# A change to a kernel

A Trainium2 kernel in raw Bass. Each change is traced through the code before it is run; then its result is given, and at the end why.

## The inputs

From the reference program:

~~~python
D_MODEL = 2048
BATCH = 1
SEQ = 256
DEPTH = 1
CTX_LEN = 256
GRID_W = 64
HEAD_DIM = 128
DA_HEADS = 8
DA_HALF = HEAD_DIM // 2
MLA_HEADS = 8
MLA_NOPE = 128
MLA_ROPE = 64
MLA_V = 128
Q_RANK = 384
KV_RANK = 256
ROPE_DIM = 64
ROPE_BASE = 10000.0
D_FF = 5632
CONV_W = 3
N_MOD = 6
EPS = 1e-6
Q_BLOCK = 128
DA_WIDTH = DA_HEADS * HEAD_DIM
MLA_WIDTH = MLA_HEADS * MLA_V
MIX_WIDTH = DA_WIDTH + MLA_WIDTH
MLA_QK = MLA_NOPE + MLA_ROPE
IN_WIDTH = 3 * DA_WIDTH + Q_RANK + KV_RANK + MLA_ROPE
DA_SCALE = 1.0 / math.sqrt(DA_HALF)
MLA_SCALE = 1.0 / math.sqrt(MLA_QK)
DEPTH_2 = 2
DN_QK_HEADS = 8
DN_V_HEADS = 16
DN_DK = 128
DN_DV = 128
DN_CONV = 4
DN_CHUNK = 64
SW_HEADS = 8
SW_PATTERNS = ((128, 1), (512, 4), (2048, 16))
SW_GROUPS = 3
SW_BLOCK = 128
ROPE_THETA = 500000.0
ROPE_DIM_2 = HEAD_DIM // 4
SC_WIDTH = 3072
SC_CONV = 3
A_Q = DN_QK_HEADS * DN_DK
A_K = DN_QK_HEADS * DN_DK
A_V = DN_V_HEADS * DN_DV
A_Z = A_V
B_Q = SW_GROUPS * SW_HEADS * HEAD_DIM
B_Z = B_V
def setup_inputs(seed=0):
    out = dict(first_inputs(seed))
    for name, value in second_inputs(seed + 1).items():
        if name != "x":
            out[name + "_2"] = value
    return out
def setup_inputs(seed=0):
    import zlib
    import numpy as np
    out = dict(_drawn_inputs(seed))
    spreads = {}
    factors = {'norm1_w': 4.827,
     'q_norm_w': 8.0,
     'kv_norm_w': 8.0,
     'lambda_q1': 4.41,
     'lambda_q2': 64.0,
     'lambda_k2': 3.883,
     'subln_w': 3.724,
     'conv_b': 8.0,
     'norm2_w': 4.902}
    for name, (base, spread) in spreads.items():
        noise = np.random.default_rng([zlib.crc32(name.encode()), seed]).standard_normal(out[name].shape)
        drawn = base * np.exp(spread * noise) if base else spread * noise
        out[name] = __import__('jax').numpy.asarray(drawn.astype(out[name].dtype))
    for name, factor in factors.items():
        out[name] = (out[name] * factor).astype(out[name].dtype)
    return out
~~~

## The kernel

This version passes the check below. Parts that the changes do not touch are left out, as marked.

~~~python
import math
from contextlib import ExitStack
import numpy as np
import concourse.bass as bass
from concourse import mybir
F32 = mybir.dt.float32
F32R = mybir.dt.float32r
ALU = mybir.AluOpType
ACT = mybir.ActivationFunctionType
AX = mybir.AxisListType.X
P = 128
SEQ = 256
TILES = SEQ // P
D = 2048
KT = D // P
CHUNK = 512
CT = CHUNK // P
GROUP = 4
RING = 4
EPS = 1e-6
HEADS = 8
HD = 128
HALF = HD // 2
DA_W = HEADS * HD
NOPE, ROPE, VD = 128, 64, 128
Q_RANK, KV_RANK = 384, 256
OFF_K, OFF_V, OFF_CQ = DA_W, 2 * DA_W, 3 * DA_W
OFF_CKV = OFF_CQ + Q_RANK
OFF_KR = OFF_CKV + KV_RANK
IN_W = OFF_KR + ROPE
# ... lines 31 to 61 left out
N_PROJ = 40
def k_groups(n_k, n_groups):
    cuts = [n_k * g // n_groups for g in range(n_groups + 1)]
    out = [(a, b - a) for a, b in zip(cuts, cuts[1:])]
    assert all(0 < n <= GROUP for _, n in out)
    return out
class Count:
    def __init__(self, engine, sem):
        self.engine, self.sem, self.n, self.loop_at = engine, sem, 0, None
# ... lines 71 to 73 left out
        i, first, per_turn, start = self.loop_at
# ... lines 75 to 77 left out
    def done(self, instruction):
        self.n += 1
        instruction.then_inc(self.sem, 1)
        if self.loop_at is None:
# ... lines 82 to 92 left out
def at(v, i, step):
    return v if i is None else v + i * step
def build_program(nc, A, out):
    with ExitStack() as ctx:
        sems = {}
        def sem(name):
            if name not in sems:
                sems[name] = ctx.enter_context(nc.semaphore(name))
            return sems[name]
# ... lines 102 to 104 left out
        def place(name, shape, dt=F32, at=None):
            size = (int(np.prod(shape[1:])) * 4 + 31) // 32 * 32
            off = top[0] if at is None else at
            if at is None:
# ... lines 109 to 119 left out
        raw = [place(f"raw{s}", [P, GROUP, CHUNK]) for s in range(RING)]
        w_hi = [place(f"w_hi{s}", [P, GROUP, CHUNK], F32R) for s in range(RING)]
        w_lo = [place(f"w_lo{s}", [P, GROUP, CHUNK], F32R) for s in range(RING)]
        A0 = top[0]
        a_hi = place("a_hi", [P, KT, SEQ], F32R)
        a_lo = place("a_lo", [P, KT, SEQ], F32R)
# ... lines 126 to 140 left out
        condf = place("condf", [P, KT, 2])
# ... lines 142 to 150 left out
        m1 = col[:, pos:pos + 2 * KT].rearrange("p (k j) -> p k j", j=2)
        sh1 = col[:, pos + 2 * KT:pos + 4 * KT].rearrange("p (k j) -> p k j", j=2)
        pos += 4 * KT
# ... lines 154 to 161 left out
        pieces, accs = N_PROJ, 0
        def layer(name, w, chunks, n_k, n_groups, k0=0, both=False):
            nonlocal pieces, accs
            layers[name] = Layer(w, chunks, k_groups(n_k, n_groups), pieces, accs, k0, both)
            pieces, accs = layers[name].p1, layers[name].c1
        layer("wo", A["w_o"][0], 4, KT, 4)
        layer("up0", A["w_up"][0], 12, KT, 4)
        layer("down0", A["w_down"][0], 4, 24, 8, k0=0)
        layer("up1", A["w_up"][0], 10, KT, 4)
        layer("down1", A["w_down"][0], 4, 20, 8, k0=24)
        hyb = A["hyb_w_in_2"][0]
        for name, chunks in HYBRID:
            layer(name, hyb, chunks, KT, 4)
        layer("hout", A["hyb_w_out_2"][0], 4, 24, 8)
        layer("scin", A["sc_w_in_2"][0], 4 * SC_W // CHUNK, KT, 4)
        layer("scout", A["sc_w_out_2"][0], 4, SC_KT, 8)
        def dram(name, shape):
            return nc.dram_tensor(name, shape, F32, kind="Internal").ap()
        MOD = dram("mod_rows", (2, ADA_COLS, CHUNK))
        PROJ = dram("proj", (2 * SEQ, IN_W))
        PQ = dram("proj_q", (SEQ, HEADS * (NOPE + ROPE)))
        PKV = dram("proj_kv", (2 * SEQ, HEADS * (NOPE + VD)))
# ... lines 184 to 192 left out
        def load_piece(sp, L, p, kt, n_k, c_at, ncols=CHUNK, i=None, step=0):
            s = p % RING
            if p >= N_PROJ + RING or i is not None:
                sp.wait_ge(sem("lo_done"), at(p - RING + 1, i, step))
            k = (L.k0 + kt) * P
            sp.dma_start(raw[s][:, 0:n_k, 0:ncols],
                         L.w[k:k + n_k * P, bass.ds(c_at, ncols)].rearrange("(k p) n -> p k n", p=P)
                         ).then_inc(sem(f"landed{s}"), 16)
        def load_chunk(sp, L, n, c_at, ncols=CHUNK, i=None, step=0, skip=0):
            for g, (kt, n_k) in enumerate(L.groups):
                if g >= skip:
                    load_piece(sp, L, L.p0 + n * L.per + g, kt, n_k, c_at, ncols, i, step)
        def split_hi(act, L, n, g, ncols=CHUNK, i=None, step=0):
            p, n_k = L.p0 + n * L.per + g, L.groups[g][1]
            s = p % RING
            act.wait_ge(sem(f"landed{s}"), at(16 * (p // RING + 1 - LAND0[s]), i, step * 16 // RING))
            act.wait_ge(sem("piece_used"), at(p - RING + 1, i, step))
            nc.scalar.activation(w_hi[s][:, 0:n_k, 0:ncols], raw[s][:, 0:n_k, 0:ncols], ACT.Copy
                                 ).then_inc(sem("hi_done"), 1)
        def split_lo(dve, L, n, g, ncols=CHUNK, i=None, step=0):
            p, n_k = L.p0 + n * L.per + g, L.groups[g][1]
            s = p % RING
            dve.wait_ge(sem("hi_done"), at(p + 1, i, step))
            nc.vector.tensor_tensor(w_lo[s][:, 0:n_k, 0:ncols], raw[s][:, 0:n_k, 0:ncols],
                                    w_hi[s][:, 0:n_k, 0:ncols].bitcast(F32), ALU.subtract
                                    ).then_inc(sem("lo_done"), 1)
# ... lines 219 to 228 left out
        def wait_acc_free(pe, c, i=None, cstep=0):
            if c // 2 > 0 or i is not None:
                pe.wait_ge(sem(f"acc_free{c % 2}"), at(c // 2, i, cstep // 2))
        def matmul_chunk(pe, L, n, c, acts, ncols=CHUNK, i=None, step=0, cstep=0, hooks={}):
            for j in range(len(acts)):
                wait_acc_free(pe, c + j, i, cstep)
            for g, (kt0, n_k) in enumerate(L.groups):
# ... lines 236 to 239 left out
                pe.wait_ge(sem("lo_done"), at(p + 1, i, step))
                for k in range(n_k):
                    kt = kt0 + k
                    for j, (hi, lo) in enumerate(acts):
                        for t in range(TILES):
                            o = ps[:, acc_pair(c + j) + t, 0:ncols]
                            h, l = hi(kt, t), lo(kt, t)
                            nc.tensor.matmul(o, h, w_hi[s][:, k, 0:ncols], start=kt == 0, stop=False)
                            nc.tensor.matmul(o, h, w_lo[s][:, k, 0:ncols], start=False, stop=False)
                            last = nc.tensor.matmul(o, l, w_hi[s][:, k, 0:ncols], start=False,
                                                    stop=kt == L.groups[-1][0] + L.groups[-1][1] - 1)
                last.then_inc(sem("piece_used"), 1)
            if "end" in hooks:
                hooks["end"]()
        def chunk_done(eng, L, n, i=None, step=0):
            eng.wait_ge(sem("piece_used"), at(L.p0 + (n + 1) * L.per, i, step))
        def tile_of(buf, first=0):
            return lambda kt, t: buf[:, first + kt, t * P:(t + 1) * P]
        RAW_PROJ = 2
        LAND0 = [N_PROJ // RING - N_PROJ // RAW_PROJ] * RAW_PROJ + [N_PROJ // RING] * (RING - RAW_PROJ)
        N_FIRST = N_ADA * RING
        ADA_RING = 5
        LATE_ORDER = tuple(part * ADA_COLS + c for part in (3, 4, 2) for c in range(ADA_COLS))
        N_LATE = len(LATE_ORDER)
# ... lines 264 to 270 stand in the diff
        BH, BL = B0 + KT * SEQ * 4, B0 + (MIX_KT + KT) * SEQ * 4
        ada_ring = [raw[2], raw[3], place("ada_h", [P, GROUP, CHUNK], at=W0 + 3 * PIECE_BYTES),
                    place("ada_l", [P, GROUP, CHUNK], at=W0 + 7 * PIECE_BYTES), place("ada_b", [P, GROUP, CHUNK], at=BH)]
        ctx_in = [place("ctx_in0", [P, D], at=W0 + 2 * PIECE_BYTES), place("ctx_in1", [P, D], at=W0 + 6 * PIECE_BYTES)]
        put_l = region(BL, X0)
        mrow = [put_l(f"mrow{i}", [P, CHUNK]) for i in range(2)]
        diag_c = put_l("diag_c", [P, TILES, P])
        scol = put_l("scol", [P, CT, 2])
        condr = put_l("condr", [P, KT, 2])
        run = [place(f"run{i}", [P, CHUNK], at=S0 + (2 * TILES + i) * CHUNK * 4) for i in range(2)]
        gate_rows = [place("gate_rows1", [P, CHUNK], at=base), place("gate_rows2", [P, CHUNK], at=W0 + 3 * PIECE_BYTES)]
        z_x = place("z_x", [P, KT, SEQ], at=A0 + KT * SEQ * 4)
        z_c = place("z_c", [P, KT, SEQ], at=B0 + MIX_KT * SEQ * 4)
        def ada_load(sp, n):
            if n >= ADA_RING:
                sp.wait_ge(sem("ada_used"), n - ADA_RING + 1)
            sp.dma_start(ada_ring[n % ADA_RING][:], A["pack_ada"][ADA_ORDER[n // RING], n % RING]
                         ).then_inc(sem(f"ada_in{n % ADA_RING}"), 16)
        def ada_sp(sp):
            sp.dma_start(condr[:], A["pack_cond"]).then_inc(sem("cond_in"), 16)
            ada_load(sp, 0)
            sp.dma_start(X[:, 0, :], A["x"][0, 0:P, :]).then_inc(sem("x_in"), 16)
            sp.dma_start(ident[:], A["const_ident"]).then_inc(sem("cols_in"), 16)
            sp.dma_start(sel2[:], A["const_sel2"]).then_inc(sem("cols_in"), 16)
            sp.dma_start(sel4[:], A["const_sel4"]).then_inc(sem("cols_in"), 16)
            ada_load(sp, 1)
            sp.dma_start(X[:, 1, :], A["x"][0, P:2 * P, :]).then_inc(sem("x_in"), 16)
            sp.dma_start(col[:, 0:N_PACKED], A["pack_cols"]).then_inc(sem("cols_in"), 16)
# ... lines 299 to 305 stand in the diff
                    proj_load(sp, dense_after[n])
        def ada_first(pe, n):
            M, g = n // RING, n % RING
            if n == 0:
                pe.wait_ge(sem("act_once"), 1)
                pe.wait_ge(sem("consts"), 1)
            if g == 0 and M >= 2:
                pe.wait_ge(sem("mrow"), M - 1)
            pe.wait_ge(sem(f"ada_in{n % ADA_RING}"), 16 * (n // ADA_RING + 1))
            for k in range(GROUP):
                last = nc.tensor.matmul(ps[32 * k:32 * k + 2, 4 + M % 2, :], condf[:, g * GROUP + k, :],
                                        ada_ring[n % ADA_RING][:, k, :], start=g == 0, stop=g == RING - 1)
            last.then_inc(sem("ada_used"), 1)
        def ada_total(pe, M):
            pe.wait_ge(sem("mrow"), M + 1)
            if M == 0:
                pe.wait_ge(sem("cols_in"), 16 * 4)
# ... lines 323 to 327 left out
        def ada_copy(dve, M):
            dve.wait_ge(sem("ada_used"), RING * (M + 1))
            if M >= 2:
                dve.wait_ge(sem("msum"), M - 1)
            nc.vector.tensor_copy(mrow[M % 2][:], ps[:, 4 + M % 2, :]).then_inc(sem("mrow"), 1)
        def ada_out(dve, chain, M):
            part, c = divmod(ADA_ORDER[M], ADA_COLS)
            kt = slice(c * CT, (c + 1) * CT)
            dve.wait_ge(sem("msum"), M + 1)
            both = ps[:, 6, 0:2 * CT].rearrange("p (b j) -> p b j", j=2)
            def pair(v):
                return v[:, kt].unsqueeze(2).to_broadcast([P, CT, 2])
            if part == 1:
                nc.vector.tensor_tensor(scol[:], both, pair(C["b_s1"]), ALU.add).then_inc(sem("cols_out"), 1)
                dve.wait_ge(sem("cols_out"), M + 1)
                chain.done(nc.vector.scalar_tensor_tensor(m1[:, kt, :], scol[:], 1.0, pair(C["norm1_w"]), ALU.add, ALU.mult))
            else:
                nc.vector.tensor_tensor(sh1[:, kt, :], both, pair(C["b_sh1"]), ALU.add).then_inc(sem("cols_out"), 1)
                dve.wait_ge(sem("cols_out"), M + 1)
        def z_place(j):
            quarter, r = divmod(j, 4)
            return r >= 2, quarter * CT + 2 * (r % 2)
# ... lines 350 to 365 left out
        def z_copy(act, j):
            act.wait_ge(sem("flip_t"), j + 1)
            nc.scalar.activation(z_tile(j).rearrange("p k s -> p (k s)"), ps[:, 7, :], ACT.Copy).then_inc(sem("z_done"), 1)
        def h_split(j):
            of_ctx, kt = z_place(j)
            return (b_hi if of_ctx else a_hi)[:, kt:kt + 2, :], (b_lo if of_ctx else a_lo)[:, kt:kt + 2, :]
        def h_form(dve, j):
            of_ctx, kt = z_place(j)
            dve.wait_ge(sem("z_done"), j + 1)
            if j >= 2:
                dve.wait_ge(sem("flip_lo"), j - 1)
            for k in range(2):
                last = nc.vector.tensor_scalar(tmp_f(j)[:, k, :], z_tile(j)[:, k, :], m1[:, kt + k, int(of_ctx):int(of_ctx) + 1],
                                               sh1[:, kt + k, int(of_ctx):int(of_ctx) + 1], ALU.mult, ALU.add)
            last.then_inc(sem("flip_f"), 1)
        def h_low(dve, j):
            hi, lo = h_split(j)
            dve.wait_ge(sem("flip_hi"), j + 1)
            nc.vector.tensor_tensor(lo, tmp_f(j), hi.bitcast(F32), ALU.subtract).then_inc(sem("flip_lo"), 1)
        def h_high(act, j):
# ... lines 386 to 399 stand in the diff
            nc.scalar.activation(condf[:], condr[:], ACT.Silu).then_inc(sem("act_once"), 1)
            act.wait_ge(sem("x_in"), 32)
            act.wait_ge(sem("consts"), 1)
# ... lines 403 to 431 stand in the diff
            ada_out(dve, chain, 0)
# ... lines 433 to 449 stand in the diff
                 "mix2": MIX_KT // 2, "n4": KT // 2}
        def flips_before(name):
            return sum(list(FLIPS.values())[:list(FLIPS).index(name)])
        def wait_rms(eng, name):
            eng.wait_ge(sem("norm_rms"), NORMS.index(name) + 1)
        def wait_diag(eng, name):
            eng.wait_ge(sem("norm_diag"), DIAGS.index(name) + 1)
        def wait_flipped(eng, name):
            eng.wait_ge(sem("flip_lo"), flips_before(name) + FLIPS[name])
        def norm_stats_act(act, name, srcs, n_ch, s_at):
            for t, src in enumerate(srcs):
                nc.scalar.activation(sq_scratch(n_ch), src, ACT.Square, accum_out=stat[:, s_at + t:s_at + t + 1]
                                     ).then_inc(sem("norm_ss"), 1)
                act.wait_ge(sem("norm_ss"), TILES * NORMS.index(name) + t + 1)
            nc.scalar.activation(stat[:, s_at:s_at + len(srcs)], stat[:, s_at:s_at + len(srcs)], ACT.Sqrt,
                                 bias=C["eps"], scale=1.0 / n_ch).then_inc(sem("norm_rms"), 1)
        sq = place("sq_scratch", [P, D], at=S0)
        def sq_scratch(n):
            return sq[:, 0:n]
        def norm_diag_dve(dve, name, n, s_at, chain, diag=diag):
# ... lines 470 to 486 left out
        def flip_hooks(pe, L, name, src, right, first_wait, ready=None):
# ... lines 488 to 495 left out
            def pairs_for(g):
                kt, n_k = L.groups[min(g, L.per - 1)]
                return (kt + n_k + 1) // 2
            def before(g):
# ... lines 500 to 502 left out
                pe.wait_ge(sem("flip_lo"), flips_before(name) + pairs_for(g))
            return {g: (lambda g=g: before(g)) for g in range(L.per)}
        def flip_dve(dve, name, n_pairs, scale, shift, hi, lo):
            m = flips_before(name)
            def low(j):
                dve.wait_ge(sem("flip_hi"), m + j + 1)
                nc.vector.tensor_tensor(lo[:, 2 * j:2 * j + 2, :], tmp_f(j), hi[:, 2 * j:2 * j + 2, :].bitcast(F32),
                                        ALU.subtract).then_inc(sem("flip_lo"), 1)
            for j in range(n_pairs):
                dve.wait_ge(sem("flip_t"), m + j + 1)
                if j >= 2:
                    dve.wait_ge(sem("flip_lo"), m + j - 1)
                for k in range(2):
# ... lines 516 to 518 left out
                    if shift is None:
                        last = nc.vector.tensor_scalar(f, src, scale(kt), None, ALU.mult)
                    else:
                        last = nc.vector.tensor_scalar(f, src, scale(kt), shift(kt), ALU.mult, ALU.add)
                last.then_inc(sem("flip_f"), 1)
                if j >= 1:
                    low(j - 1)
            low(n_pairs - 1)
        def flip_act(act, name, n_pairs, hi):
            for j in range(n_pairs):
                act.wait_ge(sem("flip_f"), flips_before(name) + j + 1)
                nc.scalar.activation(hi[:, 2 * j:2 * j + 2, :], tmp_f(j), ACT.Copy).then_inc(sem("flip_hi"), 1)
        def tmp_f(j):
            return tmp[:, j % 2, :].rearrange("p (k s) -> p k s", k=2)
        def c_of(name, first=0):
            return lambda kt: C[name][:, first + kt:first + kt + 1]
        W_IN, W_UQ, W_UKV = A["w_in"][0], A["w_uq"][0], A["w_ukv"][0]
        UQ_N = HEADS * (NOPE + ROPE) // 4
        PROJ_X, PQ_X = PROJ[SEQ:2 * SEQ], PQ
# ... lines 538 to 546 stand in the diff
                  "uq": [(0, Q_RANK // P)]}
        PIECES = [(K0, 0), (K0, 1), (K0, 2), (QL, 0), (QL, 1), (K0, 3), (QL, 2), (QL, 3)] + [
            (j, g) for j in range(KL, len(CHUNKS)) for g in range(len(GROUPS[CHUNKS[j][0]]))]
        assert len(PIECES) == N_PROJ
        ENDS = [max(p for p, (j, g) in enumerate(PIECES) if j == k) + 1 for k in range(len(CHUNKS))]
        ACC = [sum(2 if ch[4] else 1 for ch in CHUNKS[:j]) for j in range(len(CHUNKS))]
        X_STORED = [sum(ch[5] is not None for ch in CHUNKS[:j]) for j in range(len(CHUNKS) + 1)]
        C_STORED = [sum(ch[4] for ch in CHUNKS[:j]) for j in range(len(CHUNKS) + 1)]
        lat_hi = [place(f"lat_hi{m}", [P, SEQ], F32R, at=BH + m * SEQ * 4) for m in range(7)]
        lat_lo = [place(f"lat_lo{m}", [P, SEQ], F32R, at=BL + m * SEQ * 4) for m in range(7)]
# ... lines 557 to 563 stand in the diff
            kt, n_k = GROUPS[kind][g]
            return w[kt * P:(kt + n_k) * P, c0:c0 + ncols].rearrange("(k p) n -> p k n", p=P), n_k, ncols
        def proj_load(sp, p):
            src, n_k, ncols = piece(p)
            if p >= RAW_PROJ:
                sp.wait_ge(sem("lo_done"), p - RAW_PROJ + 1)
            sp.dma_start(raw[p % RAW_PROJ][:, 0:n_k, 0:ncols], src).then_inc(sem(f"landed{p % RAW_PROJ}"), 16)
        def late_slot(n):
            return raw[2 + n % LATE_SLOTS // 2][:, 2 * (n % 2):2 * (n % 2) + 2, :]
        def late_load(sp, n):
            if n < LATE_SLOTS:
                sp.wait_ge(sem("ada_used"), N_FIRST - 1 + n // 2)
            else:
                sp.wait_ge(sem("late_used"), n - LATE_SLOTS + 1)
            M, r = divmod(n, UNITS)
            sp.dma_start(late_slot(n), A["pack_ada"][LATE_ORDER[M], r // 2][:, 2 * (r % 2):2 * (r % 2) + 2, :]
                         ).then_inc(sem(f"late_in{n % LATE_SLOTS}"), 16)
        def units_after(p):
            first = sum(LATE_AFTER[:p])
            return range(first, first + LATE_AFTER[p])
        def late_ends(p):
            return [n // UNITS for n in units_after(p) if n % UNITS == UNITS - 1] if 0 <= p < N_PROJ else []
        def proj_sp(sp):
# ... lines 587 to 589 left out
            for p in range(3, N_PROJ):
                if p + RAW_PROJ < N_PROJ:
# ... lines 592 to 595 left out
            sp.wait_ge(sem("lo_done"), N_PROJ)
# ... lines 597 to 601 left out
        def proj_hi(act, p):
            _, n_k, ncols = piece(p)
            s = p % RING
            if p == 2:
                act.wait_ge(sem("flip_t"), KT)
            if p == 3:
                act.wait_ge(sem("ada_used"), 29)
            act.wait_ge(sem(f"landed{p % RAW_PROJ}"), 16 * (p // RAW_PROJ + 1))
            if p >= RING:
                act.wait_ge(sem("piece_used"), p - RING + 1)
            nc.scalar.activation(w_hi[s][:, 0:n_k, 0:ncols], raw[p % RAW_PROJ][:, 0:n_k, 0:ncols], ACT.Copy
                                 ).then_inc(sem("hi_done"), 1)
        def proj_lo(dve, p):
            _, n_k, ncols = piece(p)
            s = p % RING
            if p == 2:
                dve.wait_ge(sem("flip_t"), KT)
            if p == 3:
                dve.wait_ge(sem("ada_used"), 29)
            dve.wait_ge(sem("hi_done"), p + 1)
            nc.vector.tensor_tensor(w_lo[s][:, 0:n_k, 0:ncols], raw[p % RAW_PROJ][:, 0:n_k, 0:ncols],
                                    w_hi[s][:, 0:n_k, 0:ncols].bitcast(F32), ALU.subtract).then_inc(sem("lo_done"), 1)
        def proj_pair(c):
            return 2 * (c % 3)
        def proj_free(c):
            return sem(f"proj_free{c % 3}"), c // 3 + 1
        def store_act(act, j):
            kind, _, c0, w, both, dst = CHUNKS[j]
            c = ACC[j]
            act.wait_ge(sem("piece_used"), ENDS[j])
            if X_STORED[j]:
                act.wait_ge(sem("stored_x"), 16 * X_STORED[j])
            if j == KL:
                act.wait_ge(sem("flip_t"), LAT0 + 3)
            if j == V0:
                act.wait_ge(sem("flip_t"), LAT0 + 7)
            nc.scalar.activation(stg[0][:, :, 0:w], ps[:, proj_pair(c):proj_pair(c) + 2, 0:w], ACT.Copy
                                 ).then_inc(proj_free(c)[0], 1)
            act.wait_ge(*proj_free(c))
            if kind == "lat_q":
                return
            first = KV_RANK if kind == "lat_kv" else 0
            x_rows = dst[SEQ:2 * SEQ] if both else dst
            act.dma_start(tok(x_rows[:, c0 + first:c0 + w]), stg[0][:, :, first:w]).then_inc(sem("stored_x"), 16)
            if both:
                act.wait_ge(*proj_free(c + 1))
                act.dma_start(tok(dst[0:SEQ, c0 + first:c0 + w]), stg[1][:, :, first:w]).then_inc(sem("stored_c"), 16)
        def store_dve(dve, j):
            _, _, _, w, both, _ = CHUNKS[j]
            c = ACC[j] + 1
            if both:
                dve.wait_ge(sem("piece_used"), ENDS[j])
                if C_STORED[j]:
                    dve.wait_ge(sem("stored_c"), 16 * C_STORED[j])
                if j == V0:
                    dve.wait_ge(sem("flip_t"), LAT0 + 7)
                nc.vector.tensor_copy(stg[1][:, :, 0:w], ps[:, proj_pair(c):proj_pair(c) + 2, 0:w]).then_inc(proj_free(c)[0], 1)
# ... lines 659 to 682 left out
        def lat_flip(pe, ms):
            pe.wait_ge(sem("lat_scaled"), 1 if ms[0] < 3 else 2)
            if ms[0]:
                pe.wait_ge(sem("flip_f"), LAT0 + ms[0])
            for k, m in enumerate(ms):
                for t in range(TILES):
                    last = nc.tensor.transpose(ps[:, 7, (k * TILES + t) * P:(k * TILES + t + 1) * P], lat_source(m, t)[0], ident[:])
                last.then_inc(sem("flip_t"), 1)
        def lat_low(dve, m):
            dve.wait_ge(sem("flip_hi"), LAT0 + m + 1)
            nc.vector.tensor_tensor(lat_lo[m][:], lat_f[m % 2][:], lat_hi[m][:].bitcast(F32), ALU.subtract
                                    ).then_inc(sem("flip_lo"), 1)
        def lat_evict(dve, ms):
            for k, m in enumerate(ms):
                _, name, r = lat_source(m, 0)
                dve.wait_ge(sem("flip_t"), LAT0 + ms[-1] + 1)
                if m >= 2:
                    dve.wait_ge(sem("flip_lo"), LAT0 + m - 1)
# ... lines 701 to 704 left out
        def lat_high(act, ms):
            for m in ms:
                act.wait_ge(sem("flip_f"), LAT0 + m + 1)
                nc.scalar.activation(lat_hi[m][:], lat_f[m % 2][:], ACT.Copy).then_inc(sem("flip_hi"), 1)
        def proj_act(act):
            for p in range(4, N_PROJ + 4):
                for j in range(len(CHUNKS)):
                    if ENDS[j] + 3 == p:
                        store_act(act, j)
                        if j in (QL, KL):
                            lat_stats(act, j == QL)
                if p < N_PROJ:
                    proj_hi(act, p)
                if p - 2 in LAT_AT:
                    lat_high(act, LAT_AT[p - 2])
        def late_unit(dve, chain, n):
# ... lines 721 to 724 left out
            for k in range(2):
# ... lines 726 to 728 left out
                elif k == 0:
# ... lines 730 to 733 left out
        def late_total(pe, M):
            pe.wait_ge(sem("late_used"), UNITS * (M + 1))
            part, c = divmod(LATE_ORDER[M], ADA_COLS)
            if part == 2:
                last = nc.tensor.matmul(ps[0:CT, 7, :], sel4[:, c, :], run[M % 2][:], start=c == 0, stop=c == ADA_COLS - 1)
            else:
                pe.wait_ge(sem("cols_out"), N_ADA + M)
                for b in range(CT):
                    last = nc.tensor.matmul(ps[:, 6, 2 * b:2 * b + 2], run[M % 2][:, b * P:(b + 1) * P], sel4[:, 0, 0:2],
                                            start=True, stop=True)
            last.then_inc(sem("msum"), 1)
# ... lines 745 to 766 left out
        def proj_dve(dve, chain):
            dve.wait_ge(sem("flip_lo"), KT)
            for p in range(4, N_PROJ + 4):
                for j in range(len(CHUNKS)):
                    if ENDS[j] + 3 == p:
                        store_dve(dve, j)
                        if j in (QL, KL):
                            lat_scale(dve, chain, j == QL)
                if p < N_PROJ:
                    proj_lo(dve, p)
                if p - 2 in LAT_AT:
                    lat_evict(dve, LAT_AT[p - 2])
                for M in late_ends(p - 4):
                    late_out(dve, chain, M)
                if p < N_PROJ:
                    for n in units_after(p):
                        late_unit(dve, chain, n)
        def tile_list(tiles, first, k0=0):
            return lambda kt, t: tiles[first + kt][:, t * P:(t + 1) * P]
        def proj_acts(kind):
            if kind == "uk":
                return [(tile_list(lat_hi, f), tile_list(lat_lo, f)) for f in (3, 5)]
# ... lines 789 to 815 stand in the diff
                        o = ps[:, proj_pair(ACC[j] + i) + t, 0:ncols]
                        h, l = hi(kt, t), lo(kt, t)
# ... lines 818 to 829 stand in the diff
        q_in = [put(f"q_in{i}", [P, TILES, NOPE + ROPE]) for i in range(2)]
        k_in = [put(f"k_in{i}", [P, n_keys, HD]) for i in range(2)]
        v_in = [put(f"v_in{i}", [P, n_keys, HD]) for i in range(2)]
        qT = [put(f"qT{i}", [P, SEQ]) for i in range(2)]
        qrT = [put(f"qrT{i}", [P, SEQ]) for i in range(2)]
        kT = [put(f"kT{i}", [P, CHUNK]) for i in range(2)]
        krT = put("krT", [P, CHUNK])
        ex = [put(f"ex{i}", [P, 2, CHUNK]) for i in range(2)]
        wt = [put(f"wt{i}", [P, CHUNK]) for i in range(2)]
        wT = [put(f"wT{i}", [P, n_keys, P]) for i in range(2)]
        o_all = put_a("o_all", [P, TILES, D])
        rope_c = put_a("rope_c", [P, TILES, HD])
        rope_s = put_a("rope_s", [P, TILES, HD])
        rm = [put_a(f"rope_m{i}", [P, 2, TILES * HD]) for i in range(2)]
        kr_in = put_a("kr_in", [P, n_keys, ROPE])
        lam_in = put_a("lam_in", [P, 4, HALF])
        mx = [put_a(f"mx{i}", [P, 8]) for i in range(2)]
# ... lines 847 to 849 left out
        def ev(v, i):
            return v if i is None else v + i * 2
        def ev2(v, i):
            return v if i is None else v + i * 4
        def head_col(h, i, width):
            return h * width if i is None else h * width + i * (2 * width)
        def att_load_qk(eng, h, i=None):
            par = h % 2
            if h < HEADS:
                w = head_col(h, i, HD)
                w = w if i is None else eng.snap(w)
                srcs = (PROJ[SEQ:2 * SEQ, bass.ds(w, HD)], PROJ[:, OFF_K:][:, bass.ds(w, HD)])
                dsts = (q_in[par][:, :, 0:HD], k_in[par][:])
            else:
                wq, wk = head_col(h - HEADS, i, NOPE + ROPE), head_col(h - HEADS, i, NOPE + VD)
                if i is not None:
                    wq, wk = eng.snap(wq), eng.snap(wk)
                srcs = (PQ[:, bass.ds(wq, NOPE + ROPE)], PKV[:, bass.ds(wk, NOPE)])
                dsts = (q_in[par][:], k_in[par][:])
            for d, s_ in zip(dsts, srcs):
                eng.dma_start(d, tok(s_)).then_inc(sem(f"at_qk_in{par}"), 16)
        def att_load_v(sp, h, i=None):
            if h < HEADS:
                w = head_col(h, i, HD)
                src = PROJ[:, OFF_V:][:, bass.ds(w if i is None else sp.snap(w), HD)]
            else:
                w = head_col(h - HEADS, i, NOPE + VD)
                src = PKV[:, NOPE:][:, bass.ds(w if i is None else sp.snap(w), VD)]
# ... lines 878 to 902 left out
        def g2_total(pe):
            pe.wait_ge(sem("late_used"), N_UNITS + KT)
# ... lines 905 to 909 left out
        def att_sp(sp):
# ... lines 911 to 916 left out
            sp.dma_start(kr_in[:], tok(PROJ[:, OFF_KR:OFF_KR + ROPE])).then_inc(sem("at_tab"), 16)
# ... lines 918 to 923 left out
            for h in range(2, 2 * HEADS):
                att_load_v(sp, h)
                if h + 2 < KT:
                    g2_load(sp, h + 2)
            for g, (kt, n_k) in enumerate(WO.groups):
                sp.wait_ge(sem("late_used"), N_UNITS + KT - RING + g + 1)
                load_piece(sp, WO, WO.p0 + g, kt, n_k, 0)
        def rotate(chain, name, parts, i=None):
# ... lines 932 to 949 left out
        def att_rope(pool, chain, h, i=None):
            par = h % 2
            pool.wait_ge(sem(f"at_qk_in{par}"), at(32 * (h // 2 + 1), i, 32))
            if h >= 1 or i is not None:
# ... lines 954 to 964 left out
        def att_flip(pe, h, i=None):
            par = h % 2
            pe.wait_ge(sem("at_roped"), ev(h + 1, i))
            if h >= 1 or i is not None:
# ... lines 969 to 1025 left out
        def over_heads(eng, emit, chain=None, per=0):
# ... lines 1027 to 1104 left out
        def att_max(dve, chain, u, i=None):
# ... lines 1106 to 1112 left out
        def att_weights(dve, chain, u, i=None):
# ... lines 1114 to 1240 left out
        def up_copy(act, q, n, i=None):
# ... lines 1242 to 1244 left out
            if done >= 1 or i is not None:
                act.wait_ge(sem(f"ff_flip{n % 2}"), at(done, i, 1))
            if q == 1 and n == 0 and i is None:
# ... lines 1248 to 1251 left out
        def up_flip(pe, q, n, i=None):
# ... lines 1253 to 1255 left out
            if done >= 1 or i is not None:
# ... lines 1257 to 1262 left out
        def up_conv(dve, chain, q, j, i=None):
            done = ff_pair(q, j)
            dve.wait_ge(sem("ff_flip0"), at(done + 1, i, 1))
            if done >= 1 or i is not None:
                dve.wait_ge(sem("ff_lo"), at(done, i, 1))
            kt = FF_PARTS[q][0] + j * CT if i is None else i * CT + (FF_PARTS[q][0] + j * CT)
# ... lines 1269 to 1291 left out
        def b_tiles(buf, j, i):
            a = j * CT if i is None else i * CT + j * CT
            return buf[:, bass.ds(a, CT), :]
        def up_hi(act, q, j, i=None):
            if j == 0 and i is None and q == 1:
# ... lines 1297 to 1303 left out
        def up_pe(pe, q, hooks={}):
# ... lines 1305 to 1307 left out
            with pe.Fori(1, L.chunks // 2) as i:
                kw = dict(i=i, step=2 * L.per, cstep=2)
                matmul_chunk(pe, L, 0, L.c0, [hx], hooks={2: lambda: up_flip(pe, q, -2, i), "end": lambda: up_flip(pe, q, -1, i)}, **kw)
                matmul_chunk(pe, L, 1, L.c0 + 1, [hx], **kw)
        def up_act(act, q, skip, first_hook=None):
# ... lines 1313 to 1315 left out
            with act.Fori(1, L.chunks // 2) as i:
                kw = dict(i=i, step=2 * L.per)
# ... lines 1318 to 1321 left out
        def up_dve(dve, chain, q, skip, first_hooks={}):
# ... lines 1323 to 1325 left out
            with dve.Fori(1, L.chunks // 2) as i:
                kw = dict(i=i, step=2 * L.per)
# ... lines 1328 to 1381 left out
        S_GT = HYB_NAMES.index("gates")
# ... lines 1383 to 1391 left out
        def in_columns(s):
# ... lines 1393 to 1395 left out
            if s in CONV_AT:
                return CONV_AT.index(s) * CHUNK, CHUNK
            m = RAW_ORDER[RAW_AT.index(s)]
# ... lines 1399 to 1473 left out
        def cv_flip(pe, s):
            n = CONV_AT.index(s)
# ... lines 1476 to 1499 left out
        def cv_conv(dve, chain, s):
            n = CONV_AT.index(s)
# ... lines 1502 to 1507 left out
        def cv_silu(act, s):
            act.wait_ge(sem("cv_conv"), CONV_AT.index(s) + 1)
            nc.scalar.activation(ff, ff, ACT.Silu).then_inc(sem("cv_silu"), 1)
        def cv_back(pe, s):
            n = CONV_AT.index(s)
# ... lines 1513 to 1519 left out
        def cv_out(dve, s):
            dve.wait_ge(sem("cv_back"), CONV_AT.index(s) + 1)
            nc.vector.tensor_copy(stg[s % 2][:], ps[:, 6:8, :]).then_inc(sem("cv_out"), 1)
        def cv_store(act, s):
            n = CONV_AT.index(s)
            act.wait_ge(sem("cv_out"), n + 1)
            act.dma_start(tok(CONV[:, n * CHUNK:(n + 1) * CHUNK]), stg[s % 2][:]).then_inc(sem(f"hy_stored{s % 2}"), 16)
        def qk_squares(act, s):
            n = CONV_AT.index(s)
# ... lines 1529 to 1535 left out
        def raw_store(act, s):
            L, n = HYB[s]
            m = RAW_ORDER[RAW_AT.index(s)]
# ... lines 1539 to 1548 left out
        def hyb_act_at(act, s, g):
# ... lines 1550 to 1566 left out
            if blk_head(q, 4) is not None:
                blk_copy(act, blk_head(q, 4))
            if blk_head(q, 5) is not None:
                blk_exp(act, blk_head(q, 5))
            if blk_head(q, 7) is not None:
# ... lines 1572 to 1580 left out
        def hyb_dve_at(dve, chain, s, g, steps):
# ... lines 1582 to 1596 left out
            if blk_head(q, 6) is not None:
                blk_masked(dve, chain, blk_head(q, 6))
            if blk_head(q, 4) is not None:
                blk_diff(dve, chain, blk_head(q, 4))
            if q == Q_END - 2:
                for _ in steps:
# ... lines 1603 to 1609 left out
            if SOLVE_SLOW <= q < SOLVE_FULL and q % 2 or q >= SOLVE_FULL:
                next(steps, None)
            if q >= SOLVE_FULL:
                next(steps, None)
        def hyb_dve(dve, chain):
            steps = solve_steps(dve, chain)
            for s, (L, n) in enumerate(HYB):
                for g in range(4):
                    hyb_dve_at(dve, chain, s, g, steps)
                    if s or g == 3:
                        split_lo(dve, L, n, g, in_columns(s)[1])
        def hyb_pe_at(pe, s, g):
# ... lines 1622 to 1630 left out
            if blk_head(q, 2) is not None:
                blk_prod(pe, blk_head(q, 2))
            if blk_head(q, 0) is not None:
# ... lines 1634 to 1928 left out
        def joint_sp(sp):
# ... lines 1930 to 1932 left out
            sp.wait_ge(sem("piece_used"), HO.p0)
# ... lines 1934 to 1954 left out
        def dl_scale(pool, h):
# ... lines 1956 to 1968 left out
            if h == 2:
                pool.wait_ge(sem("piece_used"), HO.p0)
# ... lines 1971 to 2048 left out
        BANK_ORDER = FIRST_FILLS[:4] + [f for s in range(SLOTS) for part in fills_in(s) for f in part]
        def bank_free(pe, fill):
            n = BANK_ORDER.index(fill)
            if n == 0:
                pe.wait_ge(sem("cv_out"), len(CONV_AT))
            else:
                kind = BANK_ORDER[n - 1][0]
                pe.wait_ge(sem(f"{kind}_T"), sum(f[0] == kind for f in BANK_ORDER[:n]))
        def fill_pe(pe, fill):
            kind, h, part = fill
            (sw_flip if kind == "sw" else dl_flip)(pe, h, part)
# ... lines 2060 to 2134 left out
        def fill_act(act, fill):
            kind, h, part = fill
            at_ = BANK_ORDER.index(fill)
            before = sum(f[0] == kind for f in BANK_ORDER[:at_])
            act.wait_ge(sem(f"{kind}_flip"), before + 1)
            if kind == "sw":
# ... lines 2141 to 2239 left out
        def joint_dve(dve, chain):
            for s in range(SLOTS):
# ... lines 2242 to 2244 left out
                if s == 0:
                    dve.wait_ge(sem("piece_used"), HO.p0)
# ... lines 2247 to 2306 left out
        def sc_c(act, i=None):
            chunk_done(act, SI, 0, i, SB)
            if i is not None:
# ... lines 2310 to 2315 left out
        def sc_b(act, i=None):
            chunk_done(act, SI, 2, i, SB)
            if i is not None:
                act.wait_ge(sem("sc_flip"), i)
            nc.scalar.activation(stg[1][:], sc_acc(2), ACT.Copy).then_inc(sc_freed(2), 1)
        def sc_z(act, i):
            act.wait_ge(sem("piece_used"), at(SI.p0, i, SB))
# ... lines 2323 to 2326 left out
        def sc_flip(pe, i, first=False):
# ... lines 2328 to 2352 left out
        def sc_act(act):
            def turn(i, first_skip=0):
                kw = dict(i=i, step=SB)
                split_chunk(split_hi, act, SI, 0, skip=first_skip, hooks={} if i is None else {3: lambda: sc_z(act, i)}, **kw)
                split_chunk(split_hi, act, SI, 1, hooks={3: lambda: sc_c(act, i)}, **kw)
                split_chunk(split_hi, act, SI, 2, hooks={} if i is None else {1: lambda: sc_hi(act, i)}, **kw)
# ... lines 2359 to 2362 left out
        def sc_dve(dve, chain):
            def turn(i, first_skip=0):
                kw = dict(i=i, step=SB)
                split_chunk(split_lo, dve, SI, 0, skip=first_skip, hooks={} if i is None else {"end": lambda: sc_bz(dve, i)}, **kw)
                split_chunk(split_lo, dve, SI, 1, hooks={} if i is None else {3: lambda: sc_conv(dve, chain, i)}, **kw)
                h = {3: lambda: sc_u(dve, i)}
                if i is not None:
# ... lines 2370 to 2377 left out
        def sc_pe(pe, first_hooks):
            def turn(i):
                kw = dict(i=i, step=SB, cstep=4)
                for n in range(4):
                    h = {1: lambda: sc_flip(pe, i)} if n == 1 and i is not None else {}
                    if n == 0 and i is None:
# ... lines 2384 to 2386 left out
            with pe.Fori(1, 2) as i:
                kw = dict(i=i, step=SB, cstep=4)
# ... lines 2389 to 2449 left out
        def _(act):
# ... lines 2451 to 2456 left out
            flip_act(act, "mix", KT // 2, b_hi)
# ... lines 2458 to 2462 left out
            flip_act(act, "n2", KT // 2, a_hi)
# ... lines 2464 to 2472 left out
            flip_act(act, "n3", KT // 2, a_hi)
# ... lines 2474 to 2480 left out
            flip_act(act, "n4", KT // 2, a_hi)
# ... lines 2482 to 2486 left out
        def _(dve):
# ... lines 2488 to 2492 left out
            flip_dve(dve, "mix", KT // 2, lambda kt: C["subln_w"] if kt < HEADS else 1.0, None, b_hi, b_lo)
# ... lines 2494 to 2497 left out
            flip_dve(dve, "n2", KT // 2, c_of("m2"), c_of("sh2"), a_hi, a_lo)
# ... lines 2499 to 2506 left out
            flip_dve(dve, "n3", KT // 2, c_of("norm_w_2"), None, a_hi, a_lo)
# ... lines 2508 to 2513 left out
            flip_dve(dve, "n4", KT // 2, c_of("norm_w_2", 16), None, a_hi, a_lo)
# ... lines 2515 to 2565 left out
def packed(inputs):
# ... lines 2567 to 2573 left out
    ada = np.asarray(inputs["w_ada"])[0].reshape(RING, GROUP, P, N_MOD * D // CHUNK, CHUNK).transpose(3, 0, 2, 1, 4)
    return {"pack_ada": np.ascontiguousarray(ada), "pack_cols": np.concatenate([columns(parts[name]) for name, _ in PACKED_COLS], 1), "pack_cond": cond}
def kernel(**inputs):
# ... lines 2577 to 2580 left out
    for name, a in {**inputs, **constants(), **packed(inputs)}.items():
        a = np.ascontiguousarray(a)
        arrays[f"in_{name}"] = a
        aps[name] = nc.dram_tensor(f"in_{name}", a.shape, mybir.dt.from_np(a.dtype), kind="ExternalInput").ap()
    out = nc.dram_tensor("out_0", (1, SEQ, D), F32, kind="ExternalOutput").ap()
# ... lines 2586 to 2588 left out
~~~

## The check

Each version is built for the chip and then run in the instruction-level simulator with its race detector on. The run must end, and the outputs must be finite and agree with the reference within bounds. A version can fail by a data race, a semaphore race, a deadlock, NaN or inf, wrong values, a read of memory that it has not written, or a refusal by the build. The simulator fills memory that was never written with NaN and refuses most reads of bytes that still belong to an earlier tile. The race detector takes semaphore waits and drains, with what follows from them, as order. Queue order serves between TensorE's matmuls and transposes, except in the row-tile case below; on another engine it does not order a compute instruction's write after an earlier compute instruction's read, whatever the distance. It also counts as data races, when nothing orders them, two engines on one PSUM bank and 32-partition quadrant, reads included; two matmuls from different row tiles of one tiling mode into one bank and quadrant; and two Pool instructions in which different Q7 cores both read or both write the same 16 partitions, the cores being counted from each operand's start partition. A wait on an engine's compute instruction covers its earlier compute instructions. Most reads of SBUF or PSUM bytes last written under another tensor's name are refused, padding included.

## Change 1, to the kernel above

~~~diff
--- before.py
+++ after.py
@@ -264,7 +264,7 @@
         UNITS = KT // 2
         N_UNITS = N_LATE * UNITS
         LATE_SLOTS = 4
-        LATE_AFTER = [0] * 4 + [1] * 4 + [2] * 4 + [4] * 4 + [2] * 4 + [1] * 4 + [2] * 4 + [5] * 4 + [2] * 4 + [5] * 4
+        LATE_AFTER = [0] * 4 + [1] * 4 + [3] * 4 + [4] * 4 + [2] * 4 + [2] * 4 + [1] * 4 + [5] * 4 + [2] * 4 + [4] * 4
         assert sum(LATE_AFTER) == N_UNITS and len(LATE_AFTER) == N_PROJ
         W0 = base + RING * GROUP * CHUNK * 4
         PIECE_BYTES = GROUP * CHUNK * 4
@@ -299,7 +299,7 @@
             for t in range(TILES):
                 ada_load(sp, 2 + t)
                 sp.dma_start(ctx_in[t][:], A["ctx"][0, t * P:(t + 1) * P, :]).then_inc(sem("ctx_in"), 16)
-            dense_after = {10: 0, 16: 1, 24: 2, 30: 3}
+            dense_after = {10: 0, 16: 1, 24: 2, 28: 3}
             for n in range(2 + TILES, N_FIRST):
                 ada_load(sp, n)
                 if n in dense_after:
@@ -386,14 +386,17 @@
             act.wait_ge(sem("flip_f"), j + 1)
             nc.scalar.activation(h_split(j)[0], tmp_f(j), ACT.Copy).then_inc(sem("flip_hi"), 1)
         def ada_pe(pe):
+            steps = [(p, k) for p in range(3) for k in range(GROUP)]
+            step_after = dict(zip((15, 16, 17, 18, 20, 21, 22, 23, 27, 28, 29, 30), steps))
             for n in range(N_FIRST):
-                if n in (14, 21, 28):
-                    proj_piece(pe, (14, 21, 28).index(n))
                 ada_first(pe, n)
                 if n % RING == 0 and n:
                     ada_total(pe, n // RING - 1)
                 if 8 <= n < 8 + KT:
                     z_flip(pe, n - 8)
+                if n in step_after:
+                    p, k = step_after[n]
+                    proj_piece(pe, p, (k,))
             ada_total(pe, N_ADA - 1)
         def ada_act(act):
             act.wait_ge(sem("cond_in"), 16)
@@ -403,29 +406,43 @@
             norm_stats_act(act, "n1", [X[:, t, :] for t in range(TILES)], D, 0)
             act.wait_ge(sem("ctx_in"), 32)
             norm_stats_act(act, "n1c", [ctx_in[t][:] for t in range(TILES)], D, 2)
-            for j in range(4):
-                z_copy(act, j)
-            for quarter in range(3):
-                proj_hi(act, quarter)
-                for j in range(4 * quarter, 4 * quarter + 4):
-                    h_high(act, j)
-                for j in range(4 + 6 * quarter, min(10 + 6 * quarter, KT)):
-                    z_copy(act, j)
-            proj_hi(act, 3)
-            for j in range(12, KT):
-                h_high(act, j)
+            z_copy(act, 0)
+            for quarter in range(4):
+                q = 4 * quarter
+                if quarter == 0:
+                    for j in range(1, 4):
+                        z_copy(act, j)
+                        h_high(act, j - 1)
+                    h_high(act, 3)
+                    proj_hi(act, 0)
+                    for j in range(4, 9):
+                        z_copy(act, j)
+                elif quarter == 1:
+                    for j in range(4, 8):
+                        h_high(act, j)
+                        z_copy(act, j + 5)
+                    proj_hi(act, 1)
+                    for j in range(13, KT):
+                        z_copy(act, j)
+                else:
+                    if quarter == 3:
+                        proj_hi(act, 3)
+                    for j in range(q, q + 4):
+                        h_high(act, j)
+                    if quarter == 2:
+                        proj_hi(act, 2)
         def ada_dve(dve, chain):
             for b in (4, 5):
                 nc.vector.memset(ps[:, b, :], 0.0)
             nc.vector.memset(C["eps"], EPS)
             nc.vector.memset(C["zero"], 0.0)
             nc.vector.memset(sub02, LAMBDA_INIT).then_inc(sem("consts"), 1)
-            def quarter_of(q):
-                for j in range(4 * q, 4 * q + 4):
+            def forms(first, last):
+                for j in range(first, last):
                     h_form(dve, j)
-                    if j > 4 * q:
+                    if j > first:
                         h_low(dve, j - 1)
-                h_low(dve, 4 * q + 3)
+                h_low(dve, last - 1)
             ada_copy(dve, 0)
             dve.wait_ge(sem("cols_in"), 16 * 4)
             norm_diag_dve(dve, "n1", TILES, 0, chain)
@@ -433,17 +450,27 @@
             ada_copy(dve, 1)
             norm_diag_dve(dve, "n1c", TILES, 2, chain, diag_c)
             ada_out(dve, chain, 1)
-            for q in range(4):
-                if q:
-                    ada_copy(dve, 2 * q)
-                    ada_out(dve, chain, 2 * q)
-                    ada_copy(dve, 2 * q + 1)
-                    ada_out(dve, chain, 2 * q + 1)
-                if q == 3:
-                    proj_lo(dve, 3)
-                quarter_of(q)
-                if q < 3:
-                    proj_lo(dve, q)
+            forms(0, 3)
+            ada_copy(dve, 2)
+            forms(3, 4)
+            ada_out(dve, chain, 2)
+            proj_lo(dve, 0)
+            ada_copy(dve, 3)
+            ada_out(dve, chain, 3)
+            forms(4, 8)
+            proj_lo(dve, 1)
+            ada_copy(dve, 4)
+            ada_out(dve, chain, 4)
+            ada_copy(dve, 5)
+            ada_out(dve, chain, 5)
+            forms(8, 12)
+            proj_lo(dve, 2)
+            ada_copy(dve, 6)
+            ada_out(dve, chain, 6)
+            ada_copy(dve, 7)
+            ada_out(dve, chain, 7)
+            proj_lo(dve, 3)
+            forms(12, KT)
         NORMS = ("n1", "n1c", "n2", "fn", "n3", "n4", "ln")
         DIAGS = ("n1", "n1c", "n2", "n3", "n4")
         FLIPS = {"h": KT, "lat": 7, "mix": KT // 2, "n2": KT // 2, "n3": KT // 2,
@@ -538,9 +565,8 @@
         CHUNKS = (
             ("in", W_IN, OFF_K, CHUNK, True, PROJ), ("lat_q", W_IN, OFF_CQ, Q_RANK, False, None),
             ("lat_kv", W_IN, OFF_CKV, KV_RANK + ROPE, True, PROJ), ("in", W_IN, OFF_V, CHUNK, True, PROJ),
-            *[("uk", W_UKV, n * CHUNK, CHUNK, True, PKV) for n in range(4)],
-            *[("uq", W_UQ, n * UQ_N, UQ_N, False, PQ) for n in range(4)],
-            ("in", W_IN, 0, CHUNK, False, PROJ_X), ("in", W_IN, OFF_K + CHUNK, CHUNK, True, PROJ),
+            ("in", W_IN, 0, CHUNK, False, PROJ_X), *[("uk", W_UKV, n * CHUNK, CHUNK, True, PKV) for n in range(4)],
+            *[("uq", W_UQ, n * UQ_N, UQ_N, False, PQ) for n in range(4)], ("in", W_IN, OFF_K + CHUNK, CHUNK, True, PROJ),
             ("in", W_IN, CHUNK, CHUNK, False, PROJ_X), ("in", W_IN, OFF_V + CHUNK, CHUNK, True, PROJ))
         K0, QL, KL, V0 = range(4)
         GROUPS = {"in": k_groups(KT, 4), "lat_q": k_groups(KT, 4), "lat_kv": k_groups(KT, 4), "uk": [(0, KV_RANK // P)],
@@ -557,7 +583,7 @@
         lat_f = [place(f"lat_f{i}", [P, SEQ], at=b + 7 * SEQ * 4) for i, b in enumerate((BH, BL))]
         lat_junk = place("lat_junk", [P, CHUNK], at=BL + 5 * SEQ * 4)
         LAT0 = flips_before("lat")
-        LAT_AT = {10: (0, 1), 11: (2,), 13: (3, 4), 14: (5, 6)}
+        LAT_AT = {10: (0, 1), 11: (2,), 14: (3, 4), 15: (5, 6)}
         def piece(p):
             j, g = PIECES[p]
             kind, w, c0, ncols, both, _ = CHUNKS[j]
@@ -789,27 +815,28 @@
             if kind == "uq":
                 return [(tile_list(lat_hi, 0), tile_list(lat_lo, 0))]
             return [(tile_of(a_hi), tile_of(a_lo)), (tile_of(b_hi), tile_of(b_lo))]
-        def proj_piece(pe, p):
+        def proj_piece(pe, p, steps=None):
             j, g = PIECES[p]
             kind, _, _, ncols, both, _ = CHUNKS[j]
             groups = GROUPS[kind]
             kt0, n_k = groups[g]
             acts = proj_acts(kind)[0:2 if both else 1]
-            if p in LAT_AT:
-                lat_flip(pe, LAT_AT[p])
-            for M in late_ends(p - 1):
-                late_total(pe, M)
-            if g == 0:
-                for c in range(ACC[j], ACC[j] + len(acts)):
-                    if c >= 3:
-                        pe.wait_ge(proj_free(c)[0], c // 3)
-            if j in (K0, QL):
-                pe.wait_ge(sem("flip_lo"), 4 * (g + 1))
-            if kind in ("uk", "uq"):
-                pe.wait_ge(sem("flip_lo"), LAT0 + 7)
-            pe.wait_ge(sem("lo_done"), p + 1)
+            if steps is None or 0 in steps:
+                if p in LAT_AT:
+                    lat_flip(pe, LAT_AT[p])
+                for M in late_ends(p - 2):
+                    late_total(pe, M)
+                if g == 0:
+                    for c in range(ACC[j], ACC[j] + len(acts)):
+                        if c >= 3:
+                            pe.wait_ge(proj_free(c)[0], c // 3)
+                if j in (K0, QL):
+                    pe.wait_ge(sem("flip_lo"), 4 * (g + 1))
+                if kind in ("uk", "uq"):
+                    pe.wait_ge(sem("flip_lo"), LAT0 + 7)
+                pe.wait_ge(sem("lo_done"), p + 1)
             s = p % RING
-            for k in range(n_k):
+            for k in range(n_k) if steps is None else steps:
                 kt = kt0 + k
                 for i, (hi, lo) in enumerate(acts):
                     for t in range(TILES):
@@ -818,12 +845,14 @@
                         nc.tensor.matmul(o, h, w_hi[s][:, k, 0:ncols], start=kt == 0, stop=False)
                         nc.tensor.matmul(o, h, w_lo[s][:, k, 0:ncols], start=False, stop=False)
                         last = nc.tensor.matmul(o, l, w_hi[s][:, k, 0:ncols], start=False, stop=kt == groups[-1][0] + groups[-1][1] - 1)
-            last.then_inc(sem("piece_used"), 1)
+            if k == n_k - 1:
+                last.then_inc(sem("piece_used"), 1)
         def proj_pe(pe):
             for p in range(3, N_PROJ):
                 proj_piece(pe, p)
-            for M in late_ends(N_PROJ - 1):
-                late_total(pe, M)
+            for p in range(N_PROJ - 2, N_PROJ):
+                for M in late_ends(p):
+                    late_total(pe, M)
         put = region(B0, X0)
         put_a = region(A0, B0)
         n_keys = 2 * TILES
~~~

### Trace

1. The hunks in order.
- `LATE_AFTER`: new counts of late units per projection piece.
- `dense_after`: `proj_load(sp, 3)` moves from after `ada_load(30)` to after `ada_load(28)`; touches `raw[1]`, `landed1`, `lo_done`.
- `ada_pe`: pieces 0 to 2 split into 12 steps, placed after `z_flip` at n = 15–18, 20–23, 27–30; touches the projection accumulator banks and `piece_used`.
- `ada_act`: new order of `z_copy`, `h_high`, `proj_hi`; touches `z_done`, `flip_hi`, `hi_done`.
- `ada_dve`: `quarter_of` becomes `forms`; new order of `ada_copy`, `ada_out`, `proj_lo`; touches `mrow`, `cols_out`, `flip_lo`, `lo_done`.
- `CHUNKS`: the chunk `("in", W_IN, 0, ...)` moves ahead of the "uk" chunks.
- `LAT_AT`: keys 13, 14 become 14, 15.
- `proj_piece` gains `steps`; `late_ends(p - 1)` becomes `late_ends(p - 2)`; the tail of `proj_pe` covers two pieces.

2. `LATE_AFTER`: four times (0+1+3+4+2+2+1+5+2+4) = 4 × 24 = 96. `LATE_ORDER` has 3 × 4 = 12 entries and `UNITS = KT // 2` is 8, so `N_UNITS` is 96. The list has 40 entries, so the assert holds.

3. `dense_after`: does loading piece 3 early overwrite anything or hold up the ada loads? It writes `raw[3 % 2]` = `raw[1]`, which `ada_ring` does not use, behind `sp.wait_ge(sem("lo_done"), p - RAW_PROJ + 1)`, which is 2. So loads 29 to 31 now sit behind `lo_done` 2. PE needs `lo_done` 2 at n = 20 anyway, for step (1, 0), so this adds no new cycle by itself.

4. Buffers of the early pieces. `w_hi[2]` and `w_lo[2]` lie over `ctx_in`, and `if p == 2: act.wait_ge(sem("flip_t"), KT)` keeps piece 2 behind all sixteen flips. `w_hi[3]` and `w_lo[3]` lie over `ada_h` and `ada_l`. Their last users are n = 27 and n = 28 (27 % 5 = 2, 28 % 5 = 3), and `ada_used >= 29` covers both. Both helpers keep these waits wherever they are called.

5. `forms`, by hand. `forms(0, 3)` emits form 0, form 1, low 0, form 2, low 1, low 2. Form 2 waits `flip_lo >= 1`, which low 0 gives. `forms(3, 4)` emits form 3 (`flip_lo >= 2`), then low 3. Slot `tmp[j % 2]` is rewritten only after low j−2, which itself waited for `flip_hi`. The two-slot rotation survives the split.

6. The three queues must now be run against each other. The PE order inside one n is `ada_first(n)`, then `ada_total(n // RING - 1)` when n % 4 == 0, then `z_flip(n - 8)`, then a step. `ada_total(M)` opens with `pe.wait_ge(sem("mrow"), M + 1)`. `z_copy(j)` opens with `act.wait_ge(sem("flip_t"), j + 1)`. The body of `z_flip` is left out; the count of one `flip_t` per call follows from `z_copy`'s wait and from `FLIPS`' "h": KT with sixteen calls, n = 8 to 23.

7. First trips.
- n = 8: `ada_total(1)` needs `mrow` 2. `ada_copy(1)` stands on DVE after `ada_out(0)` and the n1 diagonal, which need `msum` 1 and the norms; both are reachable.
- n = 12: `ada_total(2)` needs `mrow` 3, so `ada_copy(2)`, which stands after `forms(0, 3)`. Low 2 needs `h_high(2)`, which ACT issues after `z_copy(3)`; that needs `flip_t` 4, given by `z_flip(3)` at n = 11, before n = 12. `ada_copy(2)` itself needs `ada_used` 12, also from n = 11. This trip goes through.

8. Middle trip, n = 16. `ada_total(3)` needs `mrow` 4, so `ada_copy(3)`, which stands after `proj_lo(0)`. That needs `hi_done` 1. ACT issues `proj_hi(0)` after `h_high(3)`, with only `z_copy` 0 to 3 ahead of it. `landed0` comes from the load behind `ada_load(10)`. Step (0, 0) at n = 15 needs `flip_lo` 4 and `lo_done` 1, both met from the same place. Then `z_flip(8)` runs and `z_copy(8)` follows. No cycle here.

9. Next trip, n = 20. Before it PE has issued `z_flip(0)` to `z_flip(11)`, at n = 8 to 19, so `flip_t` can reach 12. At n = 20 PE issues `ada_first(20)`, which needs `mrow` 4 and gets it, then `ada_total(4)`, which waits `mrow >= 5`. Only `ada_copy` increments `mrow`, so the fifth increment is `ada_copy(dve, 4)`.

10. Where does `ada_copy(4)` stand on DVE? The lines read `forms(4, 8)`, `proj_lo(dve, 1)`, `ada_copy(dve, 4)`. `proj_lo(1)` holds `dve.wait_ge(sem("hi_done"), p + 1)`, which is 2. Each `proj_hi` gives one `hi_done`, so `proj_hi(act, 1)` must have run.

11. Where does `proj_hi(1)` stand on ACT? In the branch `quarter == 1`:
- `for j in range(4, 8): h_high(act, j); z_copy(act, j + 5)`
- `proj_hi(act, 1)`

The trips copy j + 5 = 9, 10, 11, 12. The last is `z_copy(12)`, which waits `flip_t >= 13`, and `proj_hi(1)` is behind it on the same queue. The thirteenth flip is `z_flip(12)`, which PE calls at n = 20, after `ada_total(4)`.

12. Does anything break the ring? PE at `ada_total(4)` waits for `ada_copy(4)`; DVE waits at `proj_lo(1)` for `hi_done` 2; ACT waits at `z_copy(12)` for `flip_t` 13; `z_flip(12)` is behind PE's own wait. The wait instructions block their own sequencer in program order. The Trainium skill's architecture overview says each engine has its own instruction stream and synchronizes with the others only through semaphores, so no other path delivers these increments. All three waits are printed and hold constants: 5, 2 and 13.

13. Was the old order free of this? There ACT copied z 4 to 9 before `proj_hi(1)`, and `z_flip(9)` belongs to n = 17, ahead of `ada_total(4)`. The new order brings 10, 11 and 12 in front. The first two are harmless (n = 18 and 19); 12 crosses the total at n = 20.

14. The rest, briefly. In `proj_piece`, `if k == n_k - 1` gives one `piece_used` per piece: `steps = (k,)` with k = 3 and n_k = 4 reaches it. `late_ends(p - 2)` for p up to 39 covers pieces to 37, and the tail loop over 38 and 39 covers the remaining two. `X_STORED`, `ACC` and `ENDS` are recomputed from `CHUNKS`. With the moved chunk, pieces 16 to 19 are its groups, and `LAT_AT` at 14 and 15 stays ahead of the first "uk" piece. The bank-6 handshake around `late_total` lies partly in left-out lines; all of that comes after the stall.

15. Weighing. The three-queue cycle at n = 20 is met on every schedule, early in the kernel and before any output is written. No earlier race or illegal operand was found in the printed lines. The forecast is that the run stops with PE, DVE and ACT waiting on `mrow` 5, `hi_done` 2 and `flip_t` 13.

Verdict before the run: it deadlocks (chance of passing: 3 in 100).

### Result

The version deadlocked.

~~~text
DeadlockException: Deadlock detected!
simulate(): machine quiescent with 21 timeline(s) still parked — deadlock:
  core 0 I-1769: parked on SemWait { wait: SyncWait { sync_type: semaphore, id: 121, ant_name: Some("at_tab"), wait_mode: sem_ge_imm, wait_value: Some(112), wait_reg: None }, receive_overhead_ns: 35 }
  core 0 I-2230: parked on SemWait { wait: SyncWait { sync_type: semaphore, id: 187, ant_name: Some("flip_t"), wait_mode: sem_ge_imm, wait_value: Some(13), wait_reg: None }, receive_overhead_ns: 8 }
[cut]
~~~

## Trying a fix

Steps 9 to 12 found this fault. The printed I-2230, parked on `flip_t` 13, is `z_copy(act, 12)`; `mrow` 5 and `hi_done` 2 would be in the cut part. The `at_tab` 112 line is a different, later wait. `z_copy(12)` has to follow `proj_hi(1)`.

~~~diff
--- before.py
+++ after.py
@@ -419,9 +419,10 @@
                         z_copy(act, j)
                 elif quarter == 1:
-                    for j in range(4, 8):
+                    for j in range(4, 7):
                         h_high(act, j)
                         z_copy(act, j + 5)
+                    h_high(act, 7)
                     proj_hi(act, 1)
-                    for j in range(13, KT):
+                    for j in range(12, KT):
                         z_copy(act, j)
                 else:
~~~

Ahead of `proj_hi(1)` the last copy is now z 11, whose flip is at n = 19. So `hi_done` 2, `proj_lo(1)` and `ada_copy(4)` follow, and `ada_total(4)` passes. Copies 12 to 15 need flips up to n = 23, before `ada_total(5)` wants `mrow` 6. All sixteen copies remain. The risk is a fault hidden so far in the reordered late units, whose `run` and bank 6 waits lie partly in left-out lines; the printed counts show none. Chance of passing: 84 in 100.

The patched version passed the check.

The run confirms that the stall is gone and that no later fault shows in the check; the patched version was not run on a chip. The patch cures the fault, giving up `z_copy(12)` ahead of `proj_hi(1)`. The cause's "has to follow" is too strong. By the printed waits, moving `ada_copy(dve, 4)` ahead of `proj_lo(dve, 1)` would also open the ring.

## Why change 1 failed

The rule comes from the code and from the architecture overview that step 12 names: an engine meets its waits in program order, so a producer must not stand, directly or through other queues, behind a wait that is released only after the wait it serves. The starting kernel was safe because ACT copied only z 0 to 9 before `proj_hi(1)`, and `z_flip(9)` is at n = 17. On a chip the same waits could never be met, so the program would hang until the runtime's timeout.

The trace in hindsight. Steps 9 to 12 decided it, and they hold. The message confirms the `flip_t` wait directly and agrees with the one-flip-per-call count that step 6 inferred for the left-out `z_flip` body. The other two waits of the ring follow from printed code. The pass of the patched version bears the ring out and shows no further fault in the simulator, the bank-6 handshake that step 14 left open included.

To carry over. When a change reorders work on one or more engine queues, list for each wait what stands ahead of its producer on the producer's queue, and follow the chain around the engines wherever a wait stands ahead of an item that another engine needs.
